# A change to a kernel

A Trainium2 kernel in raw Bass. Each change is traced through the code before it is run; then its result is given, and at the end why.

## The inputs

From the reference program:

~~~python
D_MODEL = 1024
BATCH = 1
SEQ = 1024
DEPTH = 2
DEC_BATCH = 1
DEC_SEQ = 32
PAST_LEN = 256
CHUNK = 64
N_MIXERS = 2
N_GDN_LAYERS = (DEPTH + 1) // 2
N_MLSTM_LAYERS = DEPTH // 2
GDN_HEADS = 8
GDN_DK = 128
GDN_DV = 128
GDN_KW = GDN_HEADS * GDN_DK
GDN_VW = GDN_HEADS * GDN_DV
GDN_QKV = 2 * GDN_KW + GDN_VW
GDN_IN = GDN_QKV + GDN_VW + 2 * GDN_HEADS
CONV_W = 4
DT_MIN = 1e-3
DT_MAX = 0.1
ML_HEADS = 8
ML_DK = 64
ML_DV = 128
ML_KW = ML_HEADS * ML_DK
ML_VW = ML_HEADS * ML_DV
ML_IN = 2 * ML_KW + 2 * ML_VW + 2 * ML_HEADS
FFN_HIDDEN = ((-(-8 * D_MODEL // 3)) + 255) // 256 * 256
RMS_EPS = 1e-6
L2_EPS = 1e-6
NEG = -1e30
kernel_name = "hybrid_gdn_mlstm_streaming_step"
_drawn_inputs = setup_inputs
def setup_inputs(seed: int = 0) -> dict:
    key = jax.random.key(seed)
    ks = jax.random.split(key, 24)
    f32 = jnp.float32
    NG, NM = N_GDN_LAYERS, N_MLSTM_LAYERS
    def nrm(k, shape, s):
        return s * jax.random.normal(k, shape, f32)
    dt = jnp.exp(jax.random.uniform(ks[10], (NG, GDN_HEADS), f32, math.log(DT_MIN), math.log(DT_MAX)))
    return {
        "x_prompt": nrm(ks[0], (BATCH, SEQ, D_MODEL), 1.0),
        "x_sample": nrm(ks[1], (DEC_BATCH, DEC_SEQ, D_MODEL), 1.0),
        "state_gdn_conv": nrm(ks[2], (NG, DEC_BATCH, CONV_W - 1, GDN_QKV), 1.0),
        "state_gdn_S": nrm(ks[3], (NG, DEC_BATCH, GDN_HEADS, GDN_DK, GDN_DV), 0.1),
        "state_mlstm_C": nrm(ks[4], (NM, DEC_BATCH, ML_HEADS, ML_DK, ML_DV), 0.3),
        "state_mlstm_n": nrm(ks[5], (NM, DEC_BATCH, ML_HEADS, ML_DK), 0.3),
        "state_mlstm_m": nrm(ks[6], (NM, DEC_BATCH, ML_HEADS), 1.0),
        "norm_mix": 1.0 + nrm(ks[7], (DEPTH, D_MODEL), 0.01),
        "gdn_w_in": nrm(ks[8], (NG, D_MODEL, GDN_IN), D_MODEL ** -0.5),
        "gdn_conv_w": nrm(ks[9], (NG, CONV_W, GDN_QKV), CONV_W ** -0.5),
        "gdn_a_log": jnp.log(jax.random.uniform(ks[11], (NG, GDN_HEADS), f32, 1.0, 16.0)),
        "gdn_dt_bias": dt + jnp.log(-jnp.expm1(-dt)),
        "gdn_norm": 1.0 + nrm(ks[12], (NG, GDN_DV), 0.01),
        "gdn_w_out": nrm(ks[13], (NG, GDN_VW, D_MODEL), GDN_VW ** -0.5),
        "ml_w_in": nrm(ks[14], (NM, D_MODEL, ML_IN), D_MODEL ** -0.5),
        "ml_b_i": nrm(ks[15], (NM, ML_HEADS), 0.1),
        "ml_b_f": 3.0 + nrm(ks[16], (NM, ML_HEADS), 0.5),
        "ml_norm": 1.0 + nrm(ks[17], (NM, ML_VW), 0.01),
        "ml_w_out": nrm(ks[18], (NM, ML_VW, D_MODEL), ML_VW ** -0.5),
        "norm_ffn": 1.0 + nrm(ks[19], (DEPTH, D_MODEL), 0.01),
        "ffn_w_gu": nrm(ks[20], (DEPTH, D_MODEL, 2 * FFN_HIDDEN), D_MODEL ** -0.5),
        "ffn_w_down": nrm(ks[21], (DEPTH, FFN_HIDDEN, D_MODEL), FFN_HIDDEN ** -0.5),
        "norm_final": 1.0 + nrm(ks[22], (D_MODEL,), 0.01),
    }
def setup_inputs(seed=0):
    import zlib
    import numpy as np
    out = dict(_drawn_inputs(seed))
    spreads = {}
    factors = {'gdn_norm': 5.902, 'ml_norm': 8.0, 'norm_ffn': 4.747, 'norm_final': 5.652}
    for name, (base, spread) in spreads.items():
        noise = np.random.default_rng([zlib.crc32(name.encode()), seed]).standard_normal(out[name].shape)
        drawn = base * np.exp(spread * noise) if base else spread * noise
        out[name] = __import__('jax').numpy.asarray(drawn.astype(out[name].dtype))
    for name, factor in factors.items():
        out[name] = (out[name] * factor).astype(out[name].dtype)
    return out
~~~

## The kernel

This version passes the check below. Parts that the changes do not touch are left out, as marked.

~~~python
import math
from contextlib import ExitStack
import concourse.bass as bass
from concourse import mybir
ALU = mybir.AluOpType
ACT = mybir.ActivationFunctionType
AX = mybir.AxisListType
F32 = mybir.dt.float32
F32R = mybir.dt.float32r
BF16 = mybir.dt.bfloat16
P = 128
PROMPT = 1024
SAMPLE = 32
TOK = PROMPT + SAMPLE
D = 1024
KB = D // P
NU = 3
UNIT = TOK // NU
HEADS = 8
DK, DV = 128, 128
MDK = 64
FFN = 2816
FB = FFN // P
# ... lines 24 to 30 left out
CU = CW // NU
LEVELS = 7
RMS_EPS = 1e-6
# ... lines 34 to 38 left out
def unit_cols(n):
    return slice(n * UNIT, (n + 1) * UNIT)
def semaphores(nc, ctx, tag, again=False):
    made = []
    def sem(name):
        if again:
            made.append(nc.alloc_semaphore(name=f"{tag}_{name}"))
            return made[-1]
        return ctx.enter_context(nc.semaphore(f"{tag}_{name}"))
# ... lines 48 to 53 left out
def split_product(pe, out, w_hi, w_lo, rhs_hi, rhs_lo, first, last):
    pe.matmul(out, w_hi, rhs_hi, start=first, stop=False)
    pe.matmul(out, w_hi, rhs_lo, start=False, stop=False)
    return pe.matmul(out, w_lo, rhs_hi, start=False, stop=last)
# ... lines 58 to 61 left out
class WeightStream:
    def __init__(self, nc, tk, ctx, sem, name, ring, stages=2):
        self.nc, self.ring, self.stages, self.one = nc, ring, stages, tk.one
        buf = lambda s, *a: ctx.enter_context(nc.sbuf_tensor(f"{name}_{s}", *a))
        self.stage = buf("stage", [P, stages, KB, P], F32)
        self.hi = buf("hi", [P, ring, KB, P], F32R)
        self.lo = buf("lo", [P, ring, KB, P], F32R)
        self.landed = [sem(f"w_landed{s}") for s in range(stages)]
        self.hi_done = sem("w_hi_done")
        self.split_done = sem("w_split_done")
        self.checked, self.act_checked = sem("w_checked"), sem("act_checked")
    def start(self, pool):
        pool.sem_inc(self.split_done, self.stages)
# ... lines 75 to 77 left out
    def load(self, sp, j, slot, src):
        self.wait_stage(sp, j)
        sp.dma_start(self.stage[:, slot], src).then_inc(self.landed[slot], 16)
    def split(self, pool, j, stage_slot, landed_count, ring_slot, halves=(0, 1)):
        nc = self.nc
        pool.wait_ge(self.landed[stage_slot], landed_count)
        for h in halves:
            part = slice(h * KB // 2, (h + 1) * KB // 2)
            st, hi, lo = (t[:, s, part] for t, s in ((self.stage, stage_slot), (self.hi, ring_slot), (self.lo, ring_slot)))
            one = self.one[:][:, :, None].to_broadcast([P, KB // 2, P])
            nc.gpsimd.tensor_tensor(hi, st, one, ALU.mult).then_inc(self.hi_done, 1)
            pool.wait_ge(self.hi_done, j * 2 + (h + 1))
# ... lines 90 to 92 left out
    def wait_ready(self, pe, j):
        pe.wait_ge(self.split_done, j + self.stages + 1)
class Norm:
    BY_POOL = 3
    HALVES = (slice(0, KB // 2), slice(KB // 2, KB))
    def __init__(self, nc, tk, sem, buf, gain, slots, r):
        self.nc, self.tk, self.gain, self.slots, self.r = nc, tk, gain, slots, r
        self.g = buf("g", [P, KB], F32)
        self.g_in = sem("gain_landed")
        self.sq_done, self.ss_done, self.ln_done, self.r_done = sem("sq_done"), sem("ss_done"), sem("ln_done"), sem("r_done")
        self.h_done, self.hi_done = sem("h_done"), sem("hi_done")
        self.lo_done, self.pool_lo_done = sem("lo_done"), sem("pool_lo_done")
    def slot(self, n):
        return self.slots[n % len(self.slots)]
    def sync(self, sp):
        sp.dma_start(self.g[:], self.gain.rearrange("(k p) -> p k", p=P), allow_slow_non_contiguous=True).then_inc(self.g_in, 16)
    def tensor(self, pe):
        half = KB // 2
        for n in range(NU):
            for k in range(KB):
                if k % half == 0:
                    pe.wait_ge(self.sq_done, 2 * n + k // half + 1)
                mm = pe.matmul(self.tk.ps[:, n, 0:UNIT], self.tk.ones[:], self.slot(n)[:, k], start=k == 0, stop=k == KB - 1)
            mm.then_inc(self.ss_done, 1)
    def wait_split(self, engine, n):
        engine.wait_ge(self.lo_done, n + 1)
        engine.wait_ge(self.pool_lo_done, n + 1)
    def scalar(self, act):
        nc, tk, r = self.nc, self.tk, self.r
        nc.scalar.preload_act_table_set("natural_log_exp_and_others")
        def square(n):
            if n >= len(self.slots):
                self.wait_split(act, n - len(self.slots))
            for half in self.HALVES:
                nc.scalar.activation(self.slot(n)[:, half], tk.x[:, half, unit_cols(n)],
                                     ACT.Square).then_inc(self.sq_done, 1)
        def root(n):
            act.wait_ge(self.ss_done, n + 1)
            nc.scalar.activation(r[:, n], tk.ps[:, n, 0:UNIT], ACT.Ln, bias=tk.eps[:, 0:1],
                                 scale=1.0 / D).then_inc(self.ln_done, 1)
            act.wait_ge(self.ln_done, n + 1)
            nc.scalar.activation(r[:, n], r[:, n], ACT.Exp, scale=-0.5).then_inc(self.r_done, 1)
        def high(n):
            for i, half in enumerate(self.HALVES):
                act.wait_ge(self.h_done, 2 * n + i + 1)
                nc.scalar.copy(tk.hi[:, half, unit_cols(n)], self.slot(n)[:, half]).then_inc(self.hi_done, 1)
# ... lines 139 to 150 left out
    def vector(self, dve):
        nc, tk = self.nc, self.tk
        def low(n):
            dve.wait_ge(self.hi_done, 2 * n + 2)
            cols, mine = unit_cols(n), slice(self.BY_POOL, KB)
            nc.vector.tensor_tensor(tk.lo[:, mine, cols], self.slot(n)[:, mine],
                                    tk.hi[:, mine, cols].bitcast(F32), ALU.subtract).then_inc(self.lo_done, 1)
        dve.wait_ge(self.g_in, 16)
        for n in range(NU):
            if n == len(self.slots):
                low(n - 1)
            dve.wait_ge(self.r_done, n + 1)
# ... lines 163 to 171 left out
    def gpsimd(self, pool, n):
        pool.wait_ge(self.hi_done, 2 * n + 1)
        cols, mine = unit_cols(n), slice(0, self.BY_POOL)
        self.nc.gpsimd.tensor_tensor(self.tk.lo[:, mine, cols], self.slot(n)[:, mine],
                                     self.tk.hi[:, mine, cols].bitcast(F32), ALU.subtract).then_inc(self.pool_lo_done, 1)
def norm_phase(nc, tk, gain, tag):
    with ExitStack() as ctx:
        sem = semaphores(nc, ctx, tag)
        buf = lambda s, *a: ctx.enter_context(nc.sbuf_tensor(f"{tag}_{s}", *a))
        norm = Norm(nc, tk, sem, buf, gain, [buf(f"slot{n}", [P, KB, UNIT], F32)[:] for n in range(NU)],
                    buf("r", [P, NU, UNIT], F32))
        spilled = sem("x_spilled")
        block = ctx.enter_context(nc.Block())
        @block.sync
        def _(sp):
            norm.sync(sp)
            sp.dma_start(tk.x_dram, tk.x[:]).then_inc(spilled, 16)
            sp.wait_ge(spilled, 16)
        @block.tensor
        def _(pe):
            norm.tensor(pe)
        @block.scalar
        def _(act):
            norm.scalar(act)
        @block.vector
        def _(dve):
            norm.vector(dve)
            norm.wait_split(dve, NU - 1)
        @block.gpsimd
# ... lines 201 to 326 stand in the diff
        sem = semaphores(nc, ctx, "load")
        buf = lambda s, *a: ctx.enter_context(nc.sbuf_tensor(f"load_{s}", *a))
        rows = buf("rows", [P, 3, D], F32)
        landed = [sem(f"rows_landed{s}") for s in range(3)]
        made, turned, copied = sem("constants_made"), sem("turned"), sem("copied")
        block = ctx.enter_context(nc.Block())
        def size(c):
            return P if c < TILES - 1 else SAMPLE
        @block.sync
        def _(sp):
            for c in range(TILES):
                if c >= 3:
                    sp.wait_ge(turned, 2 * (c - 2))
                src = x_prompt[0, c * P:(c + 1) * P] if c < TILES - 1 else x_sample[0]
                sp.dma_start(rows[0:size(c), c % 3], src).then_inc(landed[c % 3], 16)
        @block.gpsimd
        def _(pool):
# ... lines 344 to 349 left out
            step(nc.gpsimd.memset(tk.ones[:], 1.0))
            step(nc.gpsimd.memset(tk.eps[:], RMS_EPS))
# ... lines 352 to 384 left out
        def _(dve):
            for c in range(TILES):
                for half in range(2):
                    dve.wait_ge(turned, 2 * c + half + 1)
                    src = ps[:, (c % 2) * 2 + half].rearrange("p (k t) -> p k t", k=4)[:, :, 0:size(c)]
                    nc.vector.tensor_copy(x[:, half * 4:half * 4 + 4, c * P:c * P + size(c)], src).then_inc(copied, 1)
            dve.wait_ge(copied, 2 * TILES)
def store_phase(nc, tk, gain, y_prompt, y_sample):
    ps, x = tk.ps, tk.x
    H = KB // 2
    with ExitStack() as ctx:
        sem = semaphores(nc, ctx, "store")
        buf = lambda s, *a: ctx.enter_context(nc.sbuf_tensor(f"store_{s}", *a))
        g = buf("g", [P, KB], F32)
        sq = buf("sq", [P, 2, KB, UNIT], F32)
        r = buf("r", [P, TOK], F32)
        rows = buf("rows", [P, 2, D], F32)
        g_in, sq_done, ss_done, ln_done, r_done, y_done = (
            sem("gain_landed"), sem("sq_done"), sem("ss_done"), sem("ln_done"), sem("r_done"), sem("y_done"))
        turned, copied, stored = sem("turned"), [sem("copied_by_act"), sem("copied_by_dve")], [sem("stored0"), sem("stored1")]
        block = ctx.enter_context(nc.Block())
# ... lines 406 to 417 left out
        def _(sp):
            sp.dma_start(g[:], gain.rearrange("(k p) -> p k", p=P), allow_slow_non_contiguous=True).then_inc(g_in, 16)
# ... lines 420 to 427 left out
        def _(pe):
            def sums(n):
                for k in range(KB):
                    if k % H == 0:
                        pe.wait_ge(sq_done, 2 * n + k // H + 1)
                    mm = pe.matmul(ps[:, 4 + n, 0:UNIT], tk.ones[:], sq[:, n % 2, k], start=k == 0, stop=k == KB - 1)
                mm.then_inc(ss_done, 1)
# ... lines 435 to 447 left out
        def _(act):
            nc.scalar.preload_act_table_set("natural_log_exp_and_others")
            def square(n):
                if n >= 2:
                    act.wait_ge(ss_done, n - 1)
                for half in (slice(0, H), slice(H, KB)):
                    nc.scalar.activation(sq[:, n % 2, half], x[:, half, unit_cols(n)], ACT.Square).then_inc(sq_done, 1)
            def root(n):
                act.wait_ge(ss_done, n + 1)
                nc.scalar.activation(r[:, unit_cols(n)], ps[:, 4 + n, 0:UNIT], ACT.Ln, bias=tk.eps[:, 0:1],
                                     scale=1.0 / D).then_inc(ln_done, 1)
                act.wait_ge(ln_done, n + 1)
                nc.scalar.activation(r[:, unit_cols(n)], r[:, unit_cols(n)], ACT.Exp, scale=-0.5).then_inc(r_done, 1)
            square(0)
            square(1)
            root(0)
            square(2)
            root(1)
            root(2)
            turn_back(act, nc.scalar.copy, 0)
        @block.vector
        def _(dve):
            dve.wait_ge(g_in, 16)
            for n in range(NU):
                dve.wait_ge(r_done, n + 1)
                for k in range(KB):
                    op = nc.vector.scalar_tensor_tensor(out=x[:, k, unit_cols(n)], in0=x[:, k, unit_cols(n)],
                                                        scalar=g[:, k:k + 1], in1=r[:, unit_cols(n)],
# ... lines 476 to 547 stand in the diff
    U = B * NU
    w_in = a["gdn_w_in"][0].rearrange("(k p) f -> p k f", p=P)
    def fill(r, l, place):
        if r == BATCHES:
            return {"A": 1, "B": 1, "T": 7}[place] if l < 4 else 0
        return {"P": (8, 5, 5)[r], "A": 2, "B": 1}[place]
    taps = {}
    for ch, start in enumerate((LEVELS, 2 * LEVELS, 2 * LEVELS + 4)):
        for tap in range(TAPS):
            taps[divmod(start + tap, LEVELS)] = (ch, tap)
    SUMS = ((0, 1), (2, 3), (), (4,), (5,), (), ())
    SQUARES = ((2, 3), (), (4, 5), (), (), (), ())
    ROOTS = ((), (0,), (1,), (2, 3), (4,), (5,), ())
    SCALED = ((), (), (0,), (1,), (2, 3), (4,), (5,))
# ... lines 562 to 565 left out
    with ExitStack() as ctx:
        sem = semaphores(nc, ctx, "gdn", again=True)
        buf = lambda s, *a: ctx.enter_context(nc.sbuf_tensor(f"gdn_{s}", *a))
        ws = WeightStream(nc, tk, ctx, sem, "gdn", 2)
# ... lines 570 to 576 left out
        gain = buf("gain", [P, 1], F32)
# ... lines 578 to 583 left out
        sq = buf("sq", [P, 2, CU], F32)
# ... lines 585 to 599 left out
        def load(sp, t, ahead, b):
            ws.load(sp, t * B + (ahead * B + b), b % 2, w_in[:, :, bass.ds(t * P + (ahead * P + b * D), P)])
        pro = gdn_prologue(nc, tk, sem, buf, a, w_in, ws, gates, conv_w, hist, gain, raw, qkv, tail_rows,
                           conv[0:2 * HEADS].rearrange("p a c -> p (a c)"))
        unit_done, evacuated = sem("unit_done"), sem("evacuated")
        conv_steps, conv_done, silu_done, z_silu_done = (sem("conv_steps"), sem("conv_done"), sem("silu_done"),
                                                         sem("z_silu_done"))
        taps_taken, frames_taken, cols_taken = sem("taps_taken"), sem("frames_taken"), sem("cols_taken")
        sq_done, ss_done, ln_done, rs_done, unit_len = (sem("sq_done"), sem("ss_done"), sem("ln_done"),
# ... lines 609 to 619 left out
        block = ctx.enter_context(nc.Block())
        @block.sync
        def _(sp):
# ... lines 623 to 626 left out
            def store(t):
                sp.wait_ge(s_done, t * 9 + 9)
                sp.sem_inc(ws.checked, 1)
                sp.dma_start(a["p_S"][0, 0, t], state[:, 0]).then_inc(s_out, 16)
                sp.dma_start(a["s_S"][0, 0, t], state[:, 1]).then_inc(s_out, 16)
            def head(t, ahead):
# ... lines 633 to 637 left out
                if ahead >= 1:
                    sp.wait_ge(s_out, t * 32 + 64)
                    sp.sem_inc(ws.checked, 1)
# ... lines 641 to 658 left out
        def _(pool):
            pro.gpsimd(pool)
            pool.sem_inc(evacuated, 2)
            pool.sem_inc(s_out, 32)
# ... lines 663 to 692 left out
        def _(pe):
            def piece(t, n, only_third=None):
                u, k = n // KB, n % KB
                b, cols = u // NU, unit_cols(u % NU)
# ... lines 697 to 704 left out
            def sums(h, i):
                pe.wait_ge(sq_done, h * 6 + (i + 1))
                if i >= 4:
                    pe.wait_ge(ln_done, h * 6 + (i - 3))
                pe.matmul(ps[:, 2 + i % 4, 0:CU], tk.ones[:], sq[:, i % 2], start=True, stop=True).then_inc(ss_done, 1)
# ... lines 710 to 719 left out
            def prepare(t, r, pieces):
# ... lines 721 to 727 left out
                for bank, ch in ((3, 1), (4, 0)):
                    if r > 0 and bank == 4:
                        pe.wait_ge(z_done, t * 24 + 8 * r)
                    for i in range(BATCHES):
                        cols = tile_cols(3 * r + i)
# ... lines 733 to 844 left out
        def _(act):
# ... lines 846 to 865 left out
            def silu(h, ch):
# ... lines 867 to 874 left out
            def square(h, i):
                if i < 2:
                    act.wait_ge(silu_done, h * 3 + 2)
                else:
                    act.wait_ge(ss_done, h * 6 + (i - 1))
                nc.scalar.activation(sq[:, i % 2], conv[:, i // 3, i % 3 * CU:(i % 3 + 1) * CU],
                                     ACT.Square).then_inc(sq_done, 1)
            def root(h, i):
# ... lines 883 to 898 left out
            def o_root(t, n):
                act.wait_ge(oss_done, t * 3 + (n + 1))
                nc.scalar.activation(o_work[n], ps[:, 4 + n, 0:UNIT], ACT.Ln, bias=tk.eps[:, 0:1],
                                     scale=1.0 / DV).then_inc(oln_done, 1)
# ... lines 903 to 1005 left out
        def _(dve):
# ... lines 1007 to 1013 left out
            def convolve(h, ch, tap):
                src, slot = raw[:, ch % 2], ch % 2
# ... lines 1016 to 1032 left out
            def scale(h, i):
                cols = slice(i % 3 * CU, (i % 3 + 1) * CU)
# ... lines 1035 to 1099 left out
            def finish(t, n):
                dve.wait_ge(ors_done, t * 3 + (n + 1))
                cols = o[:, unit_cols(n)]
# ... lines 1103 to 1154 left out
    ps = tk.ps
# ... lines 1156 to 1164 left out
    H = HEADS
    def sync(sp):
        sp.dma_start(ws.stage[:, 1, :, 0:2 * H], w_in[:, :, 4 * D:4 * D + 2 * H]).then_inc(w_landed, 16)
        sp.dma_start(rows[0:R, 0], a["gdn_conv_w"][0].rearrange("f (r c) -> (f r) c", c=P)).then_inc(small_in, 16)
        sp.dma_start(rows[0:RH, 1], a["state_gdn_conv"][0, 0].rearrange("f (r c) -> (f r) c", c=P)).then_inc(small_in, 16)
        sp.dma_start(gain[:], a["gdn_norm"].rearrange("a p -> p a"), allow_slow_non_contiguous=True).then_inc(small_in, 16)
        sp.dma_start(rate[:], a["gdn_a_log"].to_broadcast([P, H])).then_inc(small_in, 16)
        sp.dma_start(dtb[:], a["gdn_dt_bias"].to_broadcast([P, H])).then_inc(small_in, 16)
# ... lines 1173 to 1211 left out
    def scalar(act):
        nc.scalar.preload_act_table_set("natural_log_exp_and_others")
        do(act, 5, tmp[:, 1], tmp[:, 1], ACT.Exp)
        do(act, 6, tmp[:, 1], tmp[:, 1], ACT.Ln, bias=tk.one[:, 0:1])
        do(act, 8, rate[:], rate[:], ACT.Exp)
        do(act, 11, tmp[:, 2], ab[:, :, H:2 * H], ACT.Exp, scale=-1.0)
# ... lines 1218 to 1270 left out
def mlstm_phase(nc, tk, a):
    ps = tk.ps
    B = 3
    U = B * NU
# ... lines 1275 to 1278 left out
    with ExitStack() as ctx:
        sem = semaphores(nc, ctx, "ml", again=True)
        buf = lambda s, *sh: ctx.enter_context(nc.sbuf_tensor(f"ml_{s}", *sh))
        ws = WeightStream(nc, tk, ctx, sem, "ml", 3, stages=3)
        gates = buf("gates", [P, NQ + 1, TILES, HEADS], F32)
        gain = buf("gain", [P, HEADS], F32)
# ... lines 1285 to 1291 left out
        sq = buf("sq", [P, 2, UNIT], F32)
# ... lines 1293 to 1301 left out
        def load(sp, t, ahead, b):
# ... lines 1303 to 1312 left out
        unit_done, evacuated = sem("unit_done"), sem("evacuated")
# ... lines 1314 to 1318 left out
        sq_done, ss_done, v_done, ln_done, rs_done = (sem("sq_done"), sem("ss_done"), sem("v_done"), sem("ln_done"),
# ... lines 1320 to 1322 left out
        block = ctx.enter_context(nc.Block())
# ... lines 1324 to 1383 left out
        def _(pe):
            def piece(t, n):
                u, third = n // 3, n % 3
                b, cols = u // NU, unit_cols(u % NU)
# ... lines 1388 to 1402 left out
            def prepare(t, r, pieces):
# ... lines 1404 to 1408 left out
                for i in range(BATCHES):
                    cols = slice((3 * r + i) * P, (3 * r + i + 1) * P)
# ... lines 1411 to 1446 left out
            def sums(t, n):
                pe.wait_ge(sq_done, t * 3 + (n + 1))
                if n == 0:
                    pe.wait_ge(num_done, t * 9 + 9)
                    pe.wait_ge(s_done, t * 9 + 9)
                if n == 2:
                    pe.wait_ge(v_done, t * 3 + 1)
                pe.matmul(ps[:, 6 + n % 2, 0:UNIT], tk.ones[:], sq[:, n % 2], start=True, stop=True).then_inc(ss_done, 1)
# ... lines 1455 to 1482 left out
        def _(act):
# ... lines 1484 to 1504 left out
            def prepare(t, r, pieces):
# ... lines 1506 to 1510 left out
                for i in range(BATCHES):
                    c = 3 * r + i
                    op = nc.scalar.activation(q_scale[:, i], ps[:, 2, i * P:(i + 1) * P], ACT.Exp,
                                              bias=hg[:, 4, c:c + 1], scale=-1.0)
# ... lines 1515 to 1534 left out
            def head(t, more):
# ... lines 1536 to 1556 left out
                nc.scalar.activation(den[:, 0:TOK], den[:, 0:TOK], ACT.Square,
                                     scale=math.sqrt(DV * RMS_EPS)).then_inc(den2_done, 1)
# ... lines 1559 to 1577 left out
        def _(dve):
# ... lines 1579 to 1622 left out
            def head(t, more):
# ... lines 1624 to 1650 left out
                for n in range(NU):
                    dve.wait_ge(rs_done, t * 3 + (n + 1))
                    cols = num[:, unit_cols(n)]
# ... lines 1654 to 1666 left out
def mlstm_prologue(nc, tk, sem, buf, a, w_in, ws, gates, gain, m_end, qkv, v_tok, ab_t, full_rows):
    ps = tk.ps
    H = HEADS
# ... lines 1670 to 1681 left out
    def sync(sp):
        sp.dma_start(ws.stage[:, 2, :, 0:2 * H], w_in[:, :, 3 * D:3 * D + 2 * H]).then_inc(w_landed, 16)
        sp.dma_start(gain[:], a["ml_norm"][0].rearrange("(h p) -> p h", p=P), allow_slow_non_contiguous=True).then_inc(small_in, 16)
        sp.dma_start(bias_i[:], a["ml_b_i"].to_broadcast([P, H])).then_inc(small_in, 16)
        sp.dma_start(bias_f[:], a["ml_b_f"].to_broadcast([P, H])).then_inc(small_in, 16)
        sp.dma_start(m_end[:, 1], a["state_mlstm_m"][0].to_broadcast([P, H])).then_inc(small_in, 16)
    def gpsimd(pool):
        ws.start(pool)
        nc.gpsimd.memset(ws.hi[:, 2].bitcast(F32), 0.0).then_inc(zeroed, 1)
        nc.gpsimd.memset(ws.lo[:, 2].bitcast(F32), 0.0).then_inc(zeroed, 1)
# ... lines 1692 to 1694 left out
        nc.gpsimd.tensor_tensor(ws.hi[:, 2, :, 0:2 * H], st,
                                tk.one[:][:, :, None].to_broadcast([P, KB, 2 * H]), ALU.mult).then_inc(w_hi, 1)
        pool.wait_ge(w_hi, 1)
        nc.gpsimd.tensor_tensor(ws.lo[:, 2, :, 0:2 * H], st, ws.hi[:, 2, :, 0:2 * H].bitcast(F32),
                                ALU.subtract).then_inc(w_split, 1)
# ... lines 1700 to 1706 left out
    def tensor(pe):
# ... lines 1708 to 1723 left out
        pe.matmul(ps[:, 5, 0:R], tk.ones[:], flat(lf[:]), start=True, stop=True).then_inc(step, 1)
# ... lines 1725 to 1736 left out
    def scalar(act):
        nc.scalar.preload_act_table_set("natural_log_exp_and_others")
        do(act, 6, e[:], e[:], ACT.Exp)
        do(act, 7, e[:], e[:], ACT.Ln, bias=tk.one[:, 0:1])
# ... lines 1741 to 1743 left out
    def vector(dve):
# ... lines 1745 to 1749 left out
        for n in range(NU):
            dve.wait_ge(ab_done, n + 1)
            cp(ab_t[:, unit_cols(n)], ps[0:2 * H, 4 + n, 0:UNIT]).then_inc(ab_copied, 1)
# ... lines 1753 to 1775 left out
        for c in range(TILES):
# ... lines 1777 to 1780 left out
            do(n, tt, m_next, last[:, c], end[:, c], ALU.add); n += 1
        assert n == 50
        do(50, tt, gates[:, 5], gates[:, 4], end[:], ALU.subtract)
        do(52, tt, gates[:, 3], gates[:, 0], end[:], ALU.subtract)
        do(54, tt, gates[:, 1], gates[:, 1], gates[:, 4], ALU.max)
        do(55, tt, gates[:, 2], gates[:, 1], b[:], ALU.add)
        do(56, ts, gates[:, 3], gates[:, 3], MDK ** -0.5, None, ALU.mult)
# ... lines 1788 to 1790 left out
    pro.vector, pro.w_split, pro.ab_done, pro.step = vector, w_split, ab_done, step
    return pro
def build_trunk(nc, a):
    with ExitStack() as ctx:
        buf = lambda s, *sh: ctx.enter_context(nc.sbuf_tensor(s, *sh))
        tk = Trunk()
        tk.ps = ctx.enter_context(nc.psum_tensor("ps", [P, 8, 512], F32))
        tk.x_dram = nc.dram_tensor("x_kept", (P, KB, TOK), F32).ap()
        tk.ones, tk.ident, tk.upto = buf("ones", [P, P], F32), buf("ident", [P, P], F32), buf("upto", [P, P], F32)
        tk.later_neg = buf("later_neg", [P, P], F32)
        tk.joins = buf("joins", [P, LEVELS, P], BF16)
        tk.eps, tk.one, tk.log_dk = buf("eps", [P, 1], F32), buf("one", [P, 1], F32), buf("log_dk", [P, 1], F32)
        tk.hi, tk.lo = buf("act_hi", [P, KB, TOK], F32R), buf("act_lo", [P, KB, TOK], F32R)
        tk.x = buf("x", [P, KB, TOK], F32)
# ... lines 1805 to 1816 stand in the diff
          "ml_b_i", "ml_b_f", "ml_norm", "ml_w_out", "norm_ffn", "ffn_w_gu", "ffn_w_down", "norm_final"]
OUTPUTS = [("y_prompt", (1, PROMPT, D)), ("y_sample", (1, SAMPLE, D)),
           ("p_conv", (1, 1, HIST, 3 * D)), ("p_S", (1, 1, HEADS, DK, DV)), ("p_C", (1, 1, HEADS, MDK, DV)),
           ("p_n", (1, 1, HEADS, MDK)), ("p_m", (1, 1, HEADS)),
           ("s_conv", (1, 1, HIST, 3 * D)), ("s_S", (1, 1, HEADS, DK, DV)), ("s_C", (1, 1, HEADS, MDK, DV)),
           ("s_n", (1, 1, HEADS, MDK)), ("s_m", (1, 1, HEADS))]
def kernel(**inputs):
    import numpy as np
    import concourse.bacc as bacc
    from concourse.bass_utils import run_bass_kernel_spmd
    nc = bacc.Bacc("TRN2", target_bir_lowering=False, num_devices=1)
    arrays, a = {}, {}
    for name in INPUTS:
        arrays[f"in_{name}"] = np.ascontiguousarray(inputs[name])
# ... lines 1831 to 1836 left out
~~~

## The check

Each version is built for the chip and then run in the instruction-level simulator with its race detector on. The run must end, and the outputs must be finite and agree with the reference within bounds. A version can fail by a data race, a semaphore race, a deadlock, NaN or inf, wrong values, a read of memory that it has not written, or a refusal by the build. The simulator fills memory that was never written with NaN and refuses most reads of bytes that still belong to an earlier tile.

## Change 1, to the kernel above

~~~diff
--- before.py
+++ after.py
@@ -201,126 +201,6 @@
         def _(pool):
             for n in range(NU):
                 norm.gpsimd(pool, n)
-def ffn_phase(nc, tk, gain, w_gu, w_down, tag):
-    TURN = FB // 2
-    B = 6
-    U = 4 * NU + NU * KB
-    ps, x = tk.ps, tk.x
-    with ExitStack() as ctx:
-        sem = semaphores(nc, ctx, tag)
-        buf = lambda s, *a: ctx.enter_context(nc.sbuf_tensor(f"{tag}_{s}", *a))
-        ws = WeightStream(nc, tk, ctx, sem, tag, B)
-        gu = w_gu.rearrange("(k p) f -> p k f", p=P)
-        dn = w_down.rearrange("(j p) (m c) -> p j m c", p=P, c=P)
-        def load(sp, t):
-            for b in range(4):
-                ws.load(sp, t * B + b, b % 2, gu[:, :, bass.ds(t * (2 * P) + (b // 2 * P + b % 2 * FFN), P)])
-            for j in range(2):
-                ws.load(sp, t * B + (4 + j), j, dn[:, t * 2 + j])
-        def split(pool, t, b):
-            ws.split(pool, t * B + b, b % 2, t * 48 + (b // 2 * 16 + 16), b)
-        silu = buf("silu", [P, NU, UNIT], F32)
-        hid = buf("hid", [P, NU, UNIT], F32)
-        hid_hi = buf("hid_hi", [P, 2, NU, UNIT], F32R)
-        hid_lo = buf("hid_lo", [P, 2, NU, UNIT], F32R)
-        slots = [buf(f"slot{n}", [P, KB, UNIT], F32)[:] for n in range(2)]
-        norm = Norm(nc, tk, sem, buf, gain, slots, silu)
-        unit_done = sem("unit_done")
-        silu_done = sem("silu_done")
-        hid_done = sem("hid_done")
-        hi_done = sem("hid_hi_done")
-        lo_done = sem("hid_lo_done")
-        added = sem("added")
-        DOWN = (6, 7, 1, 2)
-        block = ctx.enter_context(nc.Block())
-        @block.sync
-        def _(sp):
-            norm.sync(sp)
-            load(sp, 0)
-            with sp.Fori(1, TURN) as t:
-                load(sp, t)
-        @block.gpsimd
-        def _(pool):
-            ws.start(pool)
-            pool.sem_inc(unit_done, U)
-            pool.sem_inc(silu_done, NU)
-            pool.sem_inc(hid_done, NU)
-            pool.sem_inc(lo_done, NU)
-            pool.sem_inc(added, 4)
-            split(pool, 0, 0)
-            split(pool, 0, 1)
-            norm.gpsimd(pool, 0)
-            split(pool, 0, 2)
-            norm.gpsimd(pool, 1)
-            norm.gpsimd(pool, 2)
-            for b in range(3, B):
-                split(pool, 0, b)
-            with pool.Fori(1, TURN) as t:
-                for b in range(B):
-                    pool.wait_ge(unit_done, t * U + (NU * (b + 1) if b < 4 else U))
-                    split(pool, t, b)
-        @block.tensor
-        def _(pe):
-            norm.tensor(pe)
-            with pe.Fori(0, TURN) as t:
-                for b in range(4):
-                    ws.wait_ready(pe, t * B + b)
-                    for n in range(NU):
-                        pe.wait_ge(hid_done if b % 2 else silu_done, t * 6 + (b // 2 * NU + n + 1))
-                        if b == 0:
-                            norm.wait_split(pe, n)
-                        if b == 0 and n >= 1:
-                            pe.wait_ge(added, t * (NU * KB) + 4)
-                        out = ps[:, b % 2 * NU + n, 0:UNIT]
-                        for k in range(KB):
-                            mm = split_product(pe, out, ws.hi[:, b, k], ws.lo[:, b, k],
-                                               tk.hi[:, k, unit_cols(n)], tk.lo[:, k, unit_cols(n)],
-                                               k == 0, k == KB - 1)
-                        mm.then_inc(unit_done, 1)
-                ws.wait_ready(pe, t * B + 5)
-                for n in range(NU):
-                    pe.wait_ge(hi_done, t * 6 + (NU + n + 1))
-                    pe.wait_ge(lo_done, t * 6 + (2 * NU + n + 1))
-                    for m in range(KB):
-                        pe.wait_ge(added, t * (NU * KB) + (n * KB + m + 1))
-                        for j in range(2):
-                            mm = split_product(pe, ps[:, DOWN[m % 4], 0:UNIT],
-                                               ws.hi[:, 4 + j, m], ws.lo[:, 4 + j, m],
-                                               hid_hi[:, j, n], hid_lo[:, j, n], j == 0, j == 1)
-                        mm.then_inc(unit_done, 1)
-        @block.scalar
-        def _(act):
-            norm.scalar(act)
-            with act.Fori(0, TURN) as t:
-                for j in range(2):
-                    for n in range(NU):
-                        act.wait_ge(unit_done, t * U + (U + 6 * j + n + 1))
-                        act.wait_ge(hid_done, t * 6 + (j * NU + n + 1))
-                        nc.scalar.activation(silu[:, n], ps[:, n, 0:UNIT], ACT.Silu).then_inc(silu_done, 1)
-                    for n in range(NU):
-                        act.wait_ge(hid_done, t * 6 + (j * NU + NU + n + 1))
-                        act.wait_ge(unit_done, t * U + U)
-                        nc.scalar.copy(hid_hi[:, j, n], hid[:, n]).then_inc(hi_done, 1)
-        @block.vector
-        def _(dve):
-            norm.vector(dve)
-            with dve.Fori(0, TURN) as t:
-                for j in range(2):
-                    for n in range(NU):
-                        dve.wait_ge(unit_done, t * U + (U + 6 * j + NU + n + 1))
-                        dve.wait_ge(silu_done, t * 6 + (j * NU + NU + n + 1))
-                        dve.wait_ge(lo_done, t * 6 + (j * NU + n + 1))
-                        nc.vector.tensor_tensor(hid[:, n], silu[:, n], ps[:, NU + n, 0:UNIT],
-                                                ALU.mult).then_inc(hid_done, 1)
-                        dve.wait_ge(hi_done, t * 6 + (j * NU + n + 1))
-                        nc.vector.tensor_tensor(hid_lo[:, j, n], hid[:, n], hid_hi[:, j, n].bitcast(F32),
-                                                ALU.subtract).then_inc(lo_done, 1)
-                for n in range(NU):
-                    for m in range(KB):
-                        dve.wait_ge(unit_done, t * U + (U + 4 * NU + n * KB + m + 1))
-                        dve.wait_ge(added, t * (NU * KB) + 4)
-                        nc.vector.tensor_tensor(x[:, m, unit_cols(n)], x[:, m, unit_cols(n)],
-                                                ps[:, DOWN[m % 4], 0:UNIT], ALU.add).then_inc(added, 1)
 def load_phase(nc, tk, x_prompt, x_sample):
     ps, x = tk.ps, tk.x
     with ExitStack() as ctx:
@@ -476,72 +356,228 @@
                                                         op0=ALU.mult, op1=ALU.mult)
                 op.then_inc(y_done, 1)
             turn_back(dve, nc.vector.tensor_copy, 1)
-def out_phase(nc, tk, w_out, tag):
+def out_ffn_phase(nc, tk, w_out, gain, w_gu, w_down, tag):
+    TURN = FB // 2
+    B = 6
+    U = 4 * NU + NU * KB
+    H = KB // 2
     ps, x = tk.ps, tk.x
     with ExitStack() as ctx:
         sem = semaphores(nc, ctx, tag)
         buf = lambda s, *a: ctx.enter_context(nc.sbuf_tensor(f"{tag}_{s}", *a))
-        ws = WeightStream(nc, tk, ctx, sem, tag, 2)
-        x_in = sem("x_landed")
+        ws = WeightStream(nc, tk, ctx, sem, tag, KB)
+        w = w_out.rearrange("(k p) f -> p k f", p=P)
+        gu = w_gu.rearrange("(k p) f -> p k f", p=P)
+        dn = w_down.rearrange("(j p) (m c) -> p j m c", p=P, c=P)
+        def load(sp, t):
+            for b in range(4):
+                ws.load(sp, t * B + (KB + b), b % 2, gu[:, :, bass.ds(t * (2 * P) + (b // 2 * P + b % 2 * FFN), P)])
+            for j in range(2):
+                ws.load(sp, t * B + (KB + 4 + j), j, dn[:, t * 2 + j])
+        def split(pool, t, b):
+            ws.split(pool, t * B + (KB + b), b % 2, t * 48 + (64 + b // 2 * 16 + 16), b)
+        g = buf("g", [P, KB], F32)
+        r = buf("r", [P, NU, UNIT], F32)
+        work = buf("work", [P, 2 * NU, UNIT], F32)
+        silu, hid = work[:, 0:NU], work[:, NU:2 * NU]
+        sq, sq_sum = work[:, 0:H], work[:, H:H + 2]
+        hid_hi = buf("hid_hi", [P, 2, NU, UNIT], F32R)
+        hid_lo = buf("hid_lo", [P, 2, NU, UNIT], F32R)
+        g_in, x_in = sem("gain_landed"), sem("x_landed")
+        o_hi_done, o_lo_done = sem("o_hi_done"), sem("o_lo_done")
+        out_done, out_added = sem("out_done"), sem("out_added")
+        x_hi_done, x_lo_done = sem("x_hi_done"), sem("x_lo_done")
+        sq_done, sq_summed, ss_done, ln_done, r_done = (sem("sq_done"), sem("sq_summed"), sem("ss_done"),
+                                                        sem("ln_done"), sem("r_done"))
         unit_done = sem("unit_done")
+        gate_done, silu_done, silu_r_done = sem("gate_done"), sem("silu_done"), sem("silu_r_done")
+        hid_done, hi_done, lo_done = sem("hid_done"), sem("hid_hi_done"), sem("hid_lo_done")
         added = sem("added")
-        hi_done, lo_done = sem("o_hi_done"), sem("o_lo_done")
-        w = w_out.rearrange("(k p) f -> p k f", p=P)
+        DOWN = (6, 7, 1, 2)
         block = ctx.enter_context(nc.Block())
         @block.sync
         def _(sp):
-            def load(t):
-                for b in range(2):
-                    ws.load(sp, t * 2 + b, b, w[:, :, bass.ds(t * (2 * P) + b * P, P)])
-            load(0)
-            sp.wait_ge(lo_done, NU)
-            sp.dma_start(x[:], tk.x_dram).then_inc(x_in, 16)
-            with sp.Fori(1, KB // 2) as t:
-                load(t)
+            sp.dma_start(g[:], gain.rearrange("(k p) -> p k", p=P), allow_slow_non_contiguous=True).then_inc(g_in, 16)
+            for m in range(2):
+                ws.load(sp, m, m, w[:, :, m * P:(m + 1) * P])
+            for n in range(NU):
+                sp.wait_ge(o_lo_done, n + 1)
+                sp.dma_start(x[:, :, unit_cols(n)], tk.x_dram[:, :, unit_cols(n)]).then_inc(x_in, 16)
+            for m in range(2, KB):
+                ws.load(sp, m, m % 2, w[:, :, m * P:(m + 1) * P])
+            load(sp, 0)
+            with sp.Fori(1, TURN) as t:
+                load(sp, t)
         @block.gpsimd
         def _(pool):
             ws.start(pool)
-            pool.sem_inc(unit_done, 6)
-            pool.sem_inc(added, 6)
-            with pool.Fori(0, KB // 2) as t:
-                for b in range(2):
-                    pool.wait_ge(unit_done, t * 6 + (3 * b + 3))
-                    ws.split(pool, t * 2 + b, b, t * 16 + 16, b)
-        @block.scalar
-        def _(act):
-            for n in range(NU):
-                nc.scalar.copy(tk.hi[:, :, unit_cols(n)], x[:, :, unit_cols(n)]).then_inc(hi_done, 1)
+            pool.sem_inc(unit_done, U)
+            pool.sem_inc(gate_done, NU)
+            pool.sem_inc(hid_done, NU)
+            pool.sem_inc(lo_done, NU)
+            pool.sem_inc(added, 4)
+            for m in range(KB):
+                ws.split(pool, m, m % 2, m // 2 * 16 + 16, m)
+            for b in range(B):
+                pool.wait_ge(out_done, 2 * KB + b + 1)
+                split(pool, 0, b)
+            with pool.Fori(1, TURN) as t:
+                for b in range(B):
+                    pool.wait_ge(unit_done, t * U + (NU * (b + 1) if b < 4 else U))
+                    split(pool, t, b)
         @block.tensor
         def _(pe):
+            def out_tile(n, m):
+                i = n * KB + m
+                if n == 0:
+                    ws.wait_ready(pe, m)
+                if i >= B:
+                    pe.wait_ge(out_added, i - B + 1)
+                for k in range(KB):
+                    mm = split_product(pe, ps[:, i % B, 0:UNIT], ws.hi[:, m, k], ws.lo[:, m, k],
+                                       tk.hi[:, k, unit_cols(n)], tk.lo[:, k, unit_cols(n)], k == 0, k == KB - 1)
+                mm.then_inc(out_done, 1)
+            def sums(n):
+                pe.wait_ge(sq_summed, 2 * n + 2)
+                if n == 2:
+                    pe.wait_ge(ln_done, 1)
+                for h in range(2):
+                    mm = pe.matmul(ps[:, 6 + n % 2, 0:UNIT], tk.ones[:], sq_sum[:, h], start=h == 0, stop=h == 1)
+                mm.then_inc(ss_done, 1)
             def turn(t, first):
-                for b in range(2):
-                    ws.wait_ready(pe, t * 2 + b)
+                for b in range(4):
+                    ws.wait_ready(pe, t * B + (KB + b))
                     for n in range(NU):
-                        pe.wait_ge(added, t * 6 + (3 * b + n + 1))
+                        pe.wait_ge(hid_done if b % 2 else gate_done, t * 6 + (b // 2 * NU + n + 1))
                         if first and b == 0:
-                            pe.wait_ge(lo_done, n + 1)
+                            pe.wait_ge(x_lo_done, KB * (n + 1))
+                            pe.wait_ge(out_added, NU * KB)
+                        if b == 0 and n >= 1:
+                            pe.wait_ge(added, t * (NU * KB) + 4)
+                        out = ps[:, b % 2 * NU + n, 0:UNIT]
                         for k in range(KB):
-                            mm = split_product(pe, ps[:, 3 * b + n, 0:UNIT], ws.hi[:, b, k], ws.lo[:, b, k],
+                            mm = split_product(pe, out, ws.hi[:, b, k], ws.lo[:, b, k],
                                                tk.hi[:, k, unit_cols(n)], tk.lo[:, k, unit_cols(n)],
                                                k == 0, k == KB - 1)
                         mm.then_inc(unit_done, 1)
+                    if first and b == 0:
+                        sums(2)
+                ws.wait_ready(pe, t * B + (KB + 5))
+                for n in range(NU):
+                    pe.wait_ge(hi_done, t * 6 + (NU + n + 1))
+                    pe.wait_ge(lo_done, t * 6 + (2 * NU + n + 1))
+                    for m in range(KB):
+                        if first and n == 0 and m < 2:
+                            pe.wait_ge(ln_done, NU)
+                        pe.wait_ge(added, t * (NU * KB) + (n * KB + m + 1))
+                        for j in range(2):
+                            mm = split_product(pe, ps[:, DOWN[m % 4], 0:UNIT],
+                                               ws.hi[:, 4 + j, m], ws.lo[:, 4 + j, m],
+                                               hid_hi[:, j, n], hid_lo[:, j, n], j == 0, j == 1)
+                        mm.then_inc(unit_done, 1)
+            for n in range(NU):
+                pe.wait_ge(o_lo_done, n + 1)
+                for m in range(KB):
+                    out_tile(n, m)
+                    if n >= 1 and m == 5:
+                        sums(n - 1)
             turn(0, True)
-            with pe.Fori(1, KB // 2) as t:
+            with pe.Fori(1, TURN) as t:
                 turn(t, False)
+        @block.scalar
+        def _(act):
+            def split_high(n):
+                act.wait_ge(out_added, KB * (n + 1))
+                if n == 0:
+                    act.wait_ge(g_in, 16)
+                for m in range(KB):
+                    nc.scalar.mul(tk.hi[:, m, unit_cols(n)], x[:, m, unit_cols(n)], g[:, m:m + 1]).then_inc(x_hi_done, 1)
+            def square(n):
+                for h in range(2):
+                    if n or h:
+                        act.wait_ge(sq_summed, 2 * n + h)
+                    nc.scalar.activation(sq, x[:, h * H:(h + 1) * H, unit_cols(n)], ACT.Square).then_inc(sq_done, 1)
+            def root(n):
+                act.wait_ge(ss_done, n + 1)
+                nc.scalar.activation(r[:, n], ps[:, 6 + n % 2, 0:UNIT], ACT.Ln, bias=tk.eps[:, 0:1],
+                                     scale=1.0 / D).then_inc(ln_done, 1)
+                act.wait_ge(ln_done, n + 1)
+                nc.scalar.activation(r[:, n], r[:, n], ACT.Exp, scale=-0.5).then_inc(r_done, 1)
+            nc.scalar.preload_act_table_set("natural_log_exp_and_others")
+            for n in range(NU):
+                nc.scalar.copy(tk.hi[:, :, unit_cols(n)], x[:, :, unit_cols(n)]).then_inc(o_hi_done, 1)
+            for n in range(NU):
+                split_high(n)
+                square(n)
+                root(n)
+            with act.Fori(0, TURN) as t:
+                for j in range(2):
+                    for n in range(NU):
+                        act.wait_ge(gate_done, t * 6 + (j * NU + NU + n + 1))
+                        nc.scalar.activation(silu[:, n], silu[:, n], ACT.Silu).then_inc(silu_done, 1)
+                    for n in range(NU):
+                        act.wait_ge(hid_done, t * 6 + (j * NU + NU + n + 1))
+                        act.wait_ge(unit_done, t * U + U)
+                        nc.scalar.copy(hid_hi[:, j, n], hid[:, n]).then_inc(hi_done, 1)
         @block.vector
         def _(dve):
+            def out_add(n, m):
+                dve.wait_ge(x_in, 16 * (n + 1))
+                dve.wait_ge(out_done, n * KB + m + 1)
+                nc.vector.tensor_tensor(x[:, m, unit_cols(n)], x[:, m, unit_cols(n)],
+                                        ps[:, (n * KB + m) % B, 0:UNIT], ALU.add).then_inc(out_added, 1)
+            def split_low(n, m):
+                dve.wait_ge(x_hi_done, n * KB + m + 1)
+                nc.vector.scalar_tensor_tensor(out=tk.lo[:, m, unit_cols(n)], in0=x[:, m, unit_cols(n)],
+                                               scalar=g[:, m:m + 1], in1=tk.hi[:, m, unit_cols(n)].bitcast(F32),
+                                               op0=ALU.mult, op1=ALU.subtract).then_inc(x_lo_done, 1)
+            def sum_blocks(n, h):
+                dve.wait_ge(sq_done, 2 * n + h + 1)
+                if n:
+                    dve.wait_ge(ss_done, n)
+                nc.vector.tensor_reduce(sq_sum[:, h], sq.rearrange("p k t -> p t k"), op=ALU.add,
+                                        axis=AX.X).then_inc(sq_summed, 1)
             for n in range(NU):
-                dve.wait_ge(hi_done, n + 1)
+                dve.wait_ge(o_hi_done, n + 1)
                 nc.vector.tensor_tensor(tk.lo[:, :, unit_cols(n)], x[:, :, unit_cols(n)],
-                                        tk.hi[:, :, unit_cols(n)].bitcast(F32), ALU.subtract).then_inc(lo_done, 1)
-            dve.wait_ge(x_in, 16)
-            with dve.Fori(0, KB // 2) as t:
-                for b in range(2):
+                                        tk.hi[:, :, unit_cols(n)].bitcast(F32), ALU.subtract).then_inc(o_lo_done, 1)
+            dve.wait_ge(g_in, 16)
+            for n in range(NU):
+                for m in range(KB):
+                    out_add(n, m)
+                    if n:
+                        for i in ((0, 1), (2, 3), (4, 5), (6, 7))[m] if m < 4 else ():
+                            split_low(n - 1, i)
+                        if m in (3, 4):
+                            sum_blocks(n - 1, m - 3)
+            for i in range(KB):
+                split_low(2, i)
+            for h in range(2):
+                sum_blocks(2, h)
+            dve.wait_ge(r_done, NU)
+            with dve.Fori(0, TURN) as t:
+                for j in range(2):
                     for n in range(NU):
-                        dve.wait_ge(unit_done, t * 6 + (6 + 3 * b + n + 1))
-                        cols = x[:, bass.ds(t * 2 + b, 1), unit_cols(n)].rearrange("p a t -> p (a t)")
-                        nc.vector.tensor_tensor(cols, cols, ps[:, 3 * b + n, 0:UNIT],
-                                                ALU.add).then_inc(added, 1)
+                        dve.wait_ge(unit_done, t * U + (U + 6 * j + n + 1))
+                        dve.wait_ge(hid_done, t * 6 + (j * NU + n + 1))
+                        nc.vector.tensor_tensor(silu[:, n], ps[:, n, 0:UNIT], r[:, n], ALU.mult).then_inc(gate_done, 1)
+                    for n in range(NU):
+                        dve.wait_ge(silu_done, t * 6 + (j * NU + n + 1))
+                        nc.vector.tensor_tensor(silu[:, n], silu[:, n], r[:, n], ALU.mult).then_inc(silu_r_done, 1)
+                        dve.wait_ge(unit_done, t * U + (U + 6 * j + NU + n + 1))
+                        dve.wait_ge(silu_r_done, t * 6 + (j * NU + n + 1))
+                        dve.wait_ge(lo_done, t * 6 + (j * NU + n + 1))
+                        nc.vector.tensor_tensor(hid[:, n], silu[:, n], ps[:, NU + n, 0:UNIT],
+                                                ALU.mult).then_inc(hid_done, 1)
+                        dve.wait_ge(hi_done, t * 6 + (j * NU + n + 1))
+                        nc.vector.tensor_tensor(hid_lo[:, j, n], hid[:, n], hid_hi[:, j, n].bitcast(F32),
+                                                ALU.subtract).then_inc(lo_done, 1)
+                for n in range(NU):
+                    for m in range(KB):
+                        dve.wait_ge(unit_done, t * U + (U + 4 * NU + n * KB + m + 1))
+                        dve.wait_ge(added, t * (NU * KB) + 4)
+                        nc.vector.tensor_tensor(x[:, m, unit_cols(n)], x[:, m, unit_cols(n)],
+                                                ps[:, DOWN[m % 4], 0:UNIT], ALU.add).then_inc(added, 1)
 def gdn_phase(nc, tk, a):
     ps = tk.ps
     B = 4
@@ -1805,12 +1841,10 @@
         load_phase(nc, tk, a["x_prompt"], a["x_sample"])
         norm_phase(nc, tk, a["norm_mix"][0], "norm0")
         gdn_phase(nc, tk, a)
-        out_phase(nc, tk, a["gdn_w_out"][0], "gdn_out")
-        ffn_phase(nc, tk, a["norm_ffn"][0], a["ffn_w_gu"][0], a["ffn_w_down"][0], "ffn0")
+        out_ffn_phase(nc, tk, a["gdn_w_out"][0], a["norm_ffn"][0], a["ffn_w_gu"][0], a["ffn_w_down"][0], "ffn0")
         norm_phase(nc, tk, a["norm_mix"][1], "norm2")
         mlstm_phase(nc, tk, a)
-        out_phase(nc, tk, a["ml_w_out"][0], "ml_out")
-        ffn_phase(nc, tk, a["norm_ffn"][1], a["ffn_w_gu"][1], a["ffn_w_down"][1], "ffn1")
+        out_ffn_phase(nc, tk, a["ml_w_out"][0], a["norm_ffn"][1], a["ffn_w_gu"][1], a["ffn_w_down"][1], "ffn1")
         store_phase(nc, tk, a["norm_final"], a["y_prompt"], a["y_sample"])
 INPUTS = ["x_prompt", "x_sample", "state_gdn_conv", "state_gdn_S", "state_mlstm_C", "state_mlstm_n", "state_mlstm_m",
           "norm_mix", "gdn_w_in", "gdn_conv_w", "gdn_a_log", "gdn_dt_bias", "gdn_norm", "gdn_w_out", "ml_w_in",
~~~

### Trace

1. The hunks, in the diff's order.
 - Hunk 1 removes `ffn_phase`: its `Norm`, two `slots`, ring of 6, and the `norm.*` waits.
 - Hunk 2 replaces `out_phase` by `out_ffn_phase`. It has a ring of `KB` = 8, new `g`, `r`, `work` (aliased as `silu`/`hid` and `sq`/`sq_sum`), and `hid_hi`/`hid_lo`. Output tiles use banks 0-5, sums use 6 and 7, down tiles use 6, 7, 1, 2. New semaphores include `out_done`, `out_added`, `x_hi_done`, `x_lo_done`, `sq_summed`, `gate_done` and `silu_r_done`. `x_in` now counts three DMAs.
 - Hunk 3 changes the two call sites.

2. Space, per partition. Trunk: x, hi and lo are 3 × 33792 = 101376; four [P,P] fp32 are 2048; joins 1792; scalars 12; total 105228. Phase: stage 8192, ring hi and lo 2 × 32768 = 65536, g 32, r 4224, work 8448, hid_hi and hid_lo 16896; total 103328. Sum 208556, against about 212,800, leaving about 4,200. The removed phase took 8192 + 49152 + 8448 + 16896 + 22528 + 32 = 105248, which is more. It fits.

3. Weight stream. Output load m uses stage slot m % 2 and `split` waits for `m // 2 * 16 + 16`: 16, 16, 32, 32, up to 64. For t=0, b=0 the wait is 64+16 = 80, the fifth load of slot 0. For t=1, b=5 it is 48+64+32+16 = 160: slot 1 has had 4+3+3 = 10 loads. The index `t * B + (KB + b)` is 8..13, then 14..19, and its parity matches b. The body of `wait_stage` is left out; its use is unchanged in form. Each stage slot keeps its own semaphore.

4. Ring reuse. Can slot b be overwritten while an output tile reads it? `pool.wait_ge(out_done, 2 * KB + b + 1)` is 17 for b=0, which is tile (2,0), the last user of slot 0; b=5 needs 22, tile (2,5). In the loop, t=1, b=0 waits 36+3 = 39: the preset 36 plus three units of turn 0. For b=4 it waits 72, all of turn 0. Closed.

5. Output tiles in PSUM. Tile i writes bank i % 6. For i=6, `out_added` ≥ 1 says tile 0 was added; for i=23 it is ≥ 18, covering i=17. Turn 0 then waits `out_added` ≥ 24 before banks 0-2, and banks 3-5 follow on the same queue. Sums use bank 6, 7, 6; the third waits `ln_done` ≥ 1. Down tiles with m<2 at n=0 wait `ln_done` ≥ 3 before banks 6 and 7. Banks 1 and 2 were last read by the gate multiplies, and `hi_done` follows the three `silu` activations, which waited on all three `gate_done`. Closed.

6. The x reload. The writer on the sync queue is:
 `sp.wait_ge(o_lo_done, n + 1)` then `sp.dma_start(x[:, :, unit_cols(n)], ...).then_inc(x_in, 16)`, for n = 0, 1, 2.
 Overwriting x is ordered after the readers, since `o_lo_done` n+1 follows `o_hi_done` n+1. The reader is `dve.wait_ge(x_in, 16 * (n + 1))` in `out_add`. Can wait 16 be met without DMA 0 complete? Between the DMAs there is only the `o_lo_done` wait. Vector issues all three low subtractions before its first `out_add`, and none of them waits on `x_in`. Nothing orders issue of DMA 1 or 2 after completion of DMA 0, so all three may be in flight.

7. What the count then means. The Trainium skill's DMA page states that a transfer's 16 comes as separate increments from up to 16 engines that finish independently, that completion is not FIFO per issuing engine, and that two DMAs in flight on one semaphore let a wait for 16·(k+1) pass before DMA k has landed. With 10 increments of DMA 0 and 6 of DMA 1, `x_in` is 16 and `out_add(0, 0)` may read partitions of x still being written. By the count alone, the same holds for 32 with DMAs 1 and 2. By the count alone, only 48 is safe.
 Could another wait cover it? `out_done` ≥ 1 depends on tile (0,0), which reads tk.hi, tk.lo and weights. Loads 0 and 1 were issued before the x DMAs and report on `landed`, so tile (0,0) does not imply that x landed. The later weight loads come after them on the same queue, but tile (0,0) does not wait for them, and their issue does not prove completion of DMA 0. Nothing closes the question. The removed `out_phase` issued a single x DMA and waited 16, and `load_phase` has `landed` per slot.

8. Norm algebra and aliases. tk.hi gets x·g, tk.lo gets x·g − hi; the gate is multiplied by r, Silu is taken, r multiplies again, and then the up bank. This equals silu(r·gate)·(r·up). `split_high(n)` waits `out_added` ≥ 8(n+1), so tk.hi of unit n has no remaining reader. `sq` is work[0:4] and `sq_sum` is work[4:6]. Their last readers end before `r_done` ≥ 3, which Vector awaits before writing `silu` or `hid`. `square` for n=0, h=1 waits `sq_summed` ≥ 1; n=2, h=1 waits 5. `sum_blocks(2, 0)` waits `ss_done` ≥ 2 before overwriting `sq_sum`. Closed.

9. Progress. Tile (1,5) is i=13 and waits `out_added` ≥ 8, then `sums(0)` needs `sq_summed` ≥ 2. Vector makes that after `out_add(1, 4)`, tile 12, already issued. Scalar needs only `out_added` ≥ 8 for unit 0. `sums(2)` needs `sq_summed` ≥ 6, made after `out_add(2, 7)` and before Vector's loop. `sum_blocks(2, 0)` needs `sums(1)`, placed at tile (2,5). No cycle.

10. Turn loop, t=0. The first gate multiply waits `unit_done` ≥ 37 and `hid_done` ≥ 1 (preset 3). Silu waits `gate_done` ≥ 4 (preset 3 + 1). `hid` waits `unit_done` ≥ 40 and `lo_done` ≥ 1. At t=10, j=1, n=2: `gate_done` 60+3+3+3 = 69 = 3+66, the last. `hid_hi` rewrites wait `unit_done` ≥ t·36+36, the previous turn's end, and `hid_lo` follows through `hi_done`. Each Vector instruction reading an earlier Vector result, such as `silu_r_done`, has its wait. Closed.

11. Operands. Each new two-tensor Vector instruction has at most one PSUM input; Pool touches none. `g` is awaited through `g_in` by Scalar and Vector, and `r` through `ln_done` and `r_done`. All start at partition 0.

12. Weighing. Space, rings, banks, aliases and counts close. The one open fault is `x_in`: waits of 16 on a semaphore that three unordered DMAs raise, so increments of different transfers can meet the same wait. This is structural and arises in the first `out_ffn_phase`. The stale read of x is its consequence. The forecast is a semaphore race on `x_in`, with a data race on x as the alternative name for it.

Verdict before the run: it fails with a semaphore race (chance of passing: 10 in 100).

### Result

The version failed with a semaphore race.

~~~text
SemaphoreRace: DVE (I-6536) waits for semaphore $123 ffn0_x_landed >= 16, which can be met by SP (I-4395) (incremented it to 16) and also by SP (I-4399) (incremented it to 48): on hardware the wait may pass after either.
~~~

## Trying a fix

Steps 6 and 7 found this fault. The Vector wait `ffn0_x_landed >= 16` is `out_add`'s at n = 0; SP's I-4395 and I-4399 are x reloads sharing `x_in`, left at 16 and 48. Each reload needs its own semaphore, which leaves all three free to overlap.

~~~diff
--- before.py
+++ after.py
@@ -384,5 +384,5 @@
         hid_hi = buf("hid_hi", [P, 2, NU, UNIT], F32R)
         hid_lo = buf("hid_lo", [P, 2, NU, UNIT], F32R)
-        g_in, x_in = sem("gain_landed"), sem("x_landed")
+        g_in, x_in = sem("gain_landed"), [sem(f"x_landed{n}") for n in range(NU)]
         o_hi_done, o_lo_done = sem("o_hi_done"), sem("o_lo_done")
         out_done, out_added = sem("out_done"), sem("out_added")
@@ -403,5 +403,5 @@
             for n in range(NU):
                 sp.wait_ge(o_lo_done, n + 1)
-                sp.dma_start(x[:, :, unit_cols(n)], tk.x_dram[:, :, unit_cols(n)]).then_inc(x_in, 16)
+                sp.dma_start(x[:, :, unit_cols(n)], tk.x_dram[:, :, unit_cols(n)]).then_inc(x_in[n], 16)
             for m in range(2, KB):
                 ws.load(sp, m, m % 2, w[:, :, m * P:(m + 1) * P])
@@ -523,5 +523,5 @@
         def _(dve):
             def out_add(n, m):
-                dve.wait_ge(x_in, 16 * (n + 1))
+                dve.wait_ge(x_in[n], 16)
                 dve.wait_ge(out_done, n * KB + m + 1)
                 nc.vector.tensor_tensor(x[:, m, unit_cols(n)], x[:, m, unit_cols(n)],
~~~

Each `x_in[n]` is raised by one DMA only, so 16 means that unit n of x has landed, and every `out_add` of that unit waits for it. Two more semaphores are needed per phase, which fits if the left-out parts hold few; no SBUF is added. The remaining risk is a fault that the first message hid, in the turn loop or the sums, whose counts close on a recount. Chance of passing: 85 in 100.

The patched version passed the check.

The run confirms that one semaphore per reload removes the reported race and that no second fault shows in the simulator; the patched version was not run on a chip. The patch cures the fault: each wait for 16 now counts one transfer. It adds no ordering and keeps all three reloads free to overlap, and the change stays whole. Its price is two more semaphores per phase.

## Why change 1 failed

The deciding rule is in the message and in the Trainium skill's DMA page: engines of one DMA finish independently, so parts of several transfers can fill one count. The removed `out_phase` was protected because one x DMA alone raised its semaphore.

A chip could be harmed too: that page reports stale partitions from this sharing in one test program, and `out_add` would then add to them. The harm here was not run.

The trace in hindsight. Steps 6 and 7 decided it, and their finding on the wait for 16 holds.

Step 9 has one false clause, "Scalar needs only `out_added` ≥ 8 for unit 0": `split_high(0)` also waits `g_in` for 16, `square(0)` waits `sq_summed` ≥ 1 before its second half, and `root(0)` waits `ss_done` ≥ 1. Vector makes that `sq_summed` count after `out_add(1, 3)`, and the tensor queue makes `ss_done` 1 in `sums(0)`, so the no-cycle finding stands.

Step 3 leaned on the left-out body of `wait_stage`. The patched version's pass supports the closings on rings, banks and counts in the simulator only.

To carry over. When several DMAs may be in flight together, as after a change that splits one into several, check that each has its own completion semaphore, that each is waited for before the next is issued, or that every wait on a shared one counts all the transfers that may be in flight by then; a smaller multiple of 16 on a shared one does not identify the transfer.
